# A change to a kernel

A Trainium2 kernel in raw Bass. Each change is traced through the code before it is run; then its result is given, and at the end why.

## The inputs

From the reference program:

~~~python
D_MODEL = 1024
BATCH = 1
SEQ = 512
DEPTH = 2
HEAD_DIM = 64
ROPE_DIM = HEAD_DIM // 4
ROPE_THETA = 500000.0
NORM_EPS = 1e-6
Q_BLOCK = 128
D_FF = 4 * D_MODEL
A_HEADS = 8
A_NOPE = HEAD_DIM - ROPE_DIM
A_KV_RANK = 256
IDX_HEADS = 8
IDX_DIM = 64
TOPK_MAX = 256
B_HEADS = 8
C_HEADS = 16
C_KV_GROUPS = 2
C_HPG = C_HEADS // C_KV_GROUPS
CMP_LEN = 32
CMP_STRIDE = 16
CMP_HIDDEN = 2 * HEAD_DIM
SEL_LEN = 64
SEL_N_MAX = 16
WINDOW = 512
N_BRANCH = 3
FORCE_SCORE = 1e4
AB_WIDTHS = (A_HEADS * HEAD_DIM, A_KV_RANK, ROPE_DIM, IDX_HEADS * IDX_DIM, IDX_DIM, IDX_HEADS,
             B_HEADS * HEAD_DIM, B_HEADS * HEAD_DIM, B_HEADS * HEAD_DIM, B_HEADS)
AB_IN = sum(AB_WIDTHS)
C_WIDTHS = (C_HEADS * HEAD_DIM,) + (C_KV_GROUPS * HEAD_DIM,) * 6 + (C_HEADS * N_BRANCH,)
C_IN = sum(C_WIDTHS)
MIX_WIDTH_AB = (A_HEADS + B_HEADS) * HEAD_DIM
MIX_WIDTH_C = C_HEADS * HEAD_DIM
N_EVEN = (DEPTH + 1) // 2
N_ODD = DEPTH // 2
DEPTH_2 = 1
CHUNK = 64
DA_HEADS = 4
DA_HEAD_DIM = 64
def setup_inputs(seed=0):
    out = dict(first_inputs(seed))
    for name, value in second_inputs(seed + 1).items():
        if name != "x":
            out[name + "_2"] = value
    return out
def setup_inputs(seed=0):
    import zlib
    import numpy as np
    out = dict(_drawn_inputs(seed))
    spreads = {}
    factors = {'a_kv_norm': 5.487,
     'a_kidx_norm': 2.954,
     'c_pe_k': 25.96,
     'c_pe_v': 5.017,
     'qn_g_2': 8.0,
     'kn_g_2': 5.425,
     'lam_q1_2': 5.761,
     'lam_k1_2': 5.164,
     'lam_q2_2': 10.753,
     'lam_k2_2': 2.804,
     'subln_g_2': 15.058,
     'sb_out_g_2': 13.511,
     'b_router_g_2': 21.704,
     'b_router_e_2': 23.264,
     'g_ffn_2': 5.74}
    for name, (base, spread) in spreads.items():
        noise = np.random.default_rng([zlib.crc32(name.encode()), seed]).standard_normal(out[name].shape)
        drawn = base * np.exp(spread * noise) if base else spread * noise
        out[name] = __import__('jax').numpy.asarray(drawn.astype(out[name].dtype))
    for name, factor in factors.items():
        out[name] = (out[name] * factor).astype(out[name].dtype)
    return out
~~~

## The kernel

This version passes the check below. Parts that the changes do not touch are left out, as marked.

~~~python
from contextlib import ExitStack
import collections
import numpy as np
import concourse.bass as bass
from concourse import mybir
from concourse.alu_op_type import AluOpType as ALU
F32 = mybir.dt.float32
I32 = mybir.dt.int32
U32 = mybir.dt.uint32
ACT = mybir.ActivationFunctionType
AX = mybir.AxisListType
P = 128
# ... lines 13 to 15 left out
HT = T // 2
NB = T // P
D_FF = 4096
FT = D_FF // P
# ... lines 20 to 48 left out
CH_2 = CH_M1 + 2 * FT
CH_2O = CH_2 + N_2
# ... lines 51 to 212 left out
        self.bank, self.filled, self.emptied = bank, filled, emptied
# ... lines 214 to 236 left out
def signals(k):
# ... lines 238 to 250 left out
    s.new("d_lg_done", "d_masked", "d_exp_done", "d_mixed", "d_t_done", "d_turned")
    s.new("z_done", "z_read", "z_read_w", "z_least", "z_log", "sp_ready", "later_done", "z_less", "a_ready", "o_normed")
def buffers(k):
# ... lines 254 to 265 left out
    k.bank = [k.stack.enter_context(nc.psum_tensor(f"bank{b}", [P, T], F32)).ap() for b in range(8)]
    k.ch6 = Channel(k.bank[6], k.s["filled6"], k.s["emptied6"])
    k.ch7 = Channel(k.bank[7], k.s["filled7"], k.s["emptied7"])
    k.channels = [k.ch6, k.ch7]
    k.turns = [Channel(k.bank[b], k.s[f"filled{b}"], k.s[f"emptied{b}"]) for b in (4, 5)]
# ... lines 271 to 273 left out
    k.m1 = [sb(f"first{q}", [P, HT], stack=k.dense) for q in range(2)]
    k.u3 = [sb(f"third{q}", [P, HT], stack=k.dense) for q in range(2)]
# ... lines 276 to 286 left out
        k.add = k.y[:, BV + 2:BV + 5, :]
# ... lines 288 to 311 left out
        k.us["co"] = quarters(sums, 3)
        k.xg = {n: sums[:, 2 * x:2 * x + 2, :].rearrange("p j t -> p (j t)").rearrange("p (l a n) -> p l a n", a=2, n=32)
                for x, n in enumerate("kv")}
        k.hid = sb("hid", [P, 4, 32], stack=st)
        k.hz = sb("hid_z", [P, 4, 32], stack=st)
        k.kc = sb("k_cmp", [P, 2, 32], stack=st)
        k.rep = sb("hid_rep", [P, 4, 32], stack=st)
        k.vcd = sb("v_cmp", [P, 4, HD], stack=st)
        k.pc = sb("p_cmp", [P, 8, 32], stack=st)
        k.pcT = sb("p_cmpT", [P, 2, P], stack=st)
        k.vcs = [k.yc[:, j, :].rearrange("p (j d) -> p j d", d=P) for j in (VC, SPARE)]
    with ExitStack() as st:
        soft_buffers(k, st)
        k.y2 = sb("y_2", [P, N_2, T], stack=st)
        k.nt = [sb(f"norm_root{b}", [P, T], stack=st) for b in range(2)]
        k.sg = sb("subln_s", [P, 1], stack=st)
        k.gq = sb("gq_s", [P, 1], stack=st)
        k.vsb = sb("v_sb", [P, NB, T], stack=st)
        k.vda = sb("v_da", [P, NB, T], stack=st)
        k.bf = sb("bias", [P, 4, T], stack=st)
        k.qsq = [v[:, m, :] for v in (k.vda, k.vsb) for m in range(4)]
        k.eda = sb("exps_da", [P, 4, T], stack=st)
# ... lines 334 to 340 stand in the diff
    k.scr = nc.dram_tensor("bias_scratch", [4, P * LV], F32, kind="Internal").ap()
def quarters(ap, n):
    return [ap[:, 2 * i:2 * i + 2, :].rearrange("p a (h t) -> p (a h) t", t=HT) for i in range(n)]
def exp_buffers(k, st):
    k.eb = k.sb("exps", [P, 6, T], stack=st)
    k.E = [k.eb[:, b, :] for b in range(6)]
def soft_buffers(k, st):
    exp_buffers(k, st)
    k.et = k.sb("expsT", [P, 2, T], stack=st)
    k.ET = [k.et[:, b, :] for b in range(2)]
    k.on2 = k.sb("o_tokens", [P, 2, T], stack=st)
    k.on = [k.on2[:, b, :].rearrange("p (b d) -> p b d", d=P) for b in range(2)]
def program(nc, t, cpack, vpack, out):
    with ExitStack() as stack:
        k = Core(nc, t, cpack, vpack, out, stack)
        signals(k)
        buffers(k)
        k.act_own, k.dve_own = Chain(k.s["act_chain"]), Chain(k.s["dve_chain"])
        tensor_program(k)
        scalar_program(k)
        vector_program(k)
        sync_program(k)
# ... lines 363 to 366 left out
DQ, DK, DV, SQ, SK, SV = 0, 4, 8, 12, 16, 20
# ... lines 368 to 373 left out
DA = [(h, b) for h in range(4) for b in range(NB)]
# ... lines 375 to 378 left out
def tensor_program(k):
# ... lines 380 to 390 left out
    pe_project(k, CH_2, N_2, "2", lambda: pe_fin_sums(k))
# ... lines 392 to 401 left out
    pe, s, ch = k.pe, k.s, k.ch7
# ... lines 403 to 414 left out
    pe, s, ch = k.pe, k.s, k.ch7
# ... lines 416 to 419 left out
def pe_fin_sums(k):
    pe, s, ch = k.pe, k.s, k.ch6
# ... lines 422 to 424 left out
    ch.end(pe.matmul(ch.bank, k.const("ones"), k.sumg, start=True, stop=True), "norm_a2")
OPENING = [c // 2 for c in (CH_AB, CH_ABO, CH_M0, CH_C, CH_CO, CH_M1, CH_2, CH_2O)]
def block_parts(k, n):
    at = {1: 0, 6: 2, 7: 4, 5: 6, 2: 1, 4: 3, 3: 5} if n in OPENING else {1: 0, 6: 1, 7: 2, 5: 3, 2: 4, 4: 5, 3: 6}
    first = 0 if n in LOW else 4 * (n % 2)
    return {p: k.bank[first + h // 2][:, h % 2 * HT:(h % 2 + 1) * HT] for p, h in at.items()}
LOW = range(CH_2 // 2, (CH_2 + N_2) // 2)
# ... lines 432 to 451 left out
def pe_block(k, c, tile, sums, at=None, order=(0, 1, 2, 3), mid=None, among=None):
# ... lines 453 to 456 left out
    part = block_parts(k, n)
# ... lines 458 to 463 left out
    if n % 2 and n not in LOW:
        for ch in k.channels:
# ... lines 466 to 470 left out
    four = [(part[1], a11, lambda j: tile(2 * j)[:, 0:HT]), (part[6], s2, lambda j: t2[:, j, :]),
            (part[7], a21, lambda j: tile(2 * j)[:, HT:T]), (part[5], s1, lambda j: t1[:, j, :])]
    if n in OPENING:
# ... lines 474 to 479 left out
        if mid is not None:
            mid()
        pe.wait_ge(s["first_out"], n + 1)
    else:
        for at, (bank, w, x) in enumerate(four):
# ... lines 485 to 489 left out
            if among is not None:
                among(at)
    pe_low(k, n, 2)
    for j in range(4):
        ins = pe.matmul(part[2], a12[:, j, :], tile(2 * j + 1)[:, 0:HT], start=j == 0, stop=j == 3)
    ins.then_inc(s["prod_done"], 1)
    if among is not None:
# ... lines 497 to 502 left out
    if among is not None:
# ... lines 504 to 507 left out
    for j in range(4):
        ins = pe.matmul(part[3], s4[:, j, :], tile(2 * j + 1)[:, HT:T], start=j == 0, stop=j == 3)
    ins.then_inc(s["prod_done"], 1)
def single_parts(k, n):
    part = block_parts(k, n)
    return part[1], part[6], part[7]
def pe_single(k, c, tile, sums):
# ... lines 515 to 518 left out
    if n % 2:
        for ch in k.channels:
# ... lines 521 to 523 left out
    for j in range(4):
        ins = pe.matmul(left, even[:, j, :], tile(2 * j)[:, 0:HT], start=j == 0, stop=j == 3)
    ins.then_inc(s["prod_done"], 1)
    for j in range(4):
        ins = pe.matmul(top, odd[:, j, :], tile(2 * j + 1)[:, 0:HT], start=j == 0, stop=j == 3)
# ... lines 529 to 532 left out
    for j in range(4):
        pe.matmul(bottom, odd[:, j, :], tile(2 * j + 1)[:, HT:T], start=False, stop=j == 3).then_inc(s["prod_done"], 1)
def pe_project(k, first, n, name, mid):
    for j in range(0, n, 2):
        pe_block(k, first + j, lambda kk: k.u[:, kk, :], k.us[name], None if j else PAIRS[name], mid=None if j else mid,
# ... lines 538 to 544 left out
def pe_out(k, first, name, order=(0, 1, 2, 3)):
    for j in range(0, N_O, 2):
        pe_block(k, first + j, lambda kk: k.u[:, kk, :], k.us[name], None if j else PAIRS[name], order)
def pe_mlp(k, first, layer, mid):
    pe, s = k.pe, k.s
    for i, (kind, q) in enumerate(MLP):
        for j in range(0, KT, 2):
            c = first + KT * i + j
            if kind == "up":
                start = i == 0 and j == 0
                pe_block(k, c, lambda kk: k.um[:, kk, :], k.us[f"m{layer}"], PAIRS[f"m{layer}"] if start else None, mid=mid if start else None)
# ... lines 556 to 563 left out
def pe_turn(k, ch, name, tiles):
    pe = k.pe
    pe.wait_ge(ch.emptied, ch.n)
    for m, src in enumerate(tiles):
        ins = pe.transpose(ch.bank[:, m * P:(m + 1) * P], src, k.const("ident"))
    ch.end(ins, name)
def pe_ab_prepare(k):
# ... lines 571 to 577 left out
    pe_turn(k, k.ch6, "w_idx", [y[:, MI, b * P:(b + 1) * P] for b in range(NB)])
    for b in range(NB):
        pe_turn(k, k.channels[(b + 1) % 2], ("v_fox", b), [y[:, BV + m, b * P:(b + 1) * P] for m in range(4)])
# ... lines 581 to 589 left out
    pe, y, ch = k.pe, k.y, k.ch7
# ... lines 591 to 595 left out
    pe, y, ch = k.pe, k.y, k.ch7
# ... lines 597 to 629 left out
    for step in range(len(SOFT) + 4):
# ... lines 631 to 653 left out
    pe, s, ch = k.pe, k.s, k.ch7
# ... lines 655 to 681 left out
def gate_rows(m, a, n, first=0):
    at = HD * a + 32 * (m % 2) + first
    return slice(at, at + n)
def pe_soft_turn(k, n):
    pe, s = k.pe, k.s
    kind, m, b = SOFT[n]
    for a in range(2):
# ... lines 689 to 693 left out
        e = k.E[(2 * n + a) % 6]
# ... lines 695 to 698 left out
    pe, s, ch = k.pe, k.s, k.ch6
# ... lines 700 to 709 left out
    pe, s, ch = k.pe, k.s, k.ch7
# ... lines 711 to 717 left out
def pe_c_among(k, i, part):
    pe, s, y = k.pe, k.s, k.yc
    turned = lambda ch, name, j: pe_turn(k, ch, name, [y[:, j, b * P:(b + 1) * P] for b in range(NB)])
# ... lines 721 to 751 left out
    ch = k.ch6
# ... lines 753 to 755 left out
    pe, s, ch = k.pe, k.s, k.ch6
# ... lines 757 to 766 left out
    for step in range(len(NSA) + 5):
# ... lines 768 to 810 left out
    pe, s, ch = k.pe, k.s, k.ch6
# ... lines 812 to 824 left out
    pe, ch = k.pe, k.ch7
# ... lines 826 to 830 left out
def pe_cmp_turn(k, m):
    pe, s, ch = k.pe, k.s, k.ch7
    flat = k.pc.rearrange("p a n -> p (a n)")
    pe.wait_ge(s["cmp_weights"], m + 1)
    pe.wait_ge(ch.emptied, ch.n)
    for h in range(2):
        ins = pe.transpose(ch.bank[:, h * P:(h + 1) * P], flat[:, h * P:(h + 1) * P], k.const("ident"))
    ch.end(ins, ("cmpT", m))
def pe_cmp_values(k, m):
    pe, s = k.pe, k.s
    pe.wait_ge(k.ch7.emptied, k.ch7.at["cmpT", m])
    pe.wait_ge(k.ch6.emptied, k.ch6.n)
    for b in range(NB):
        v = k.vcd[:, 2 * (b % 2):2 * (b % 2) + 2, :].rearrange("p a d -> p (a d)")
        pe.matmul(k.ch6.bank[:, b * P:(b + 1) * P], v, k.pcT[:, b // 2, :], start=b == 0, stop=False)
def pe_o_norm(k, t):
    pe, s, ch = k.pe, k.s, k.ch7
    n = len(k.square_free)
    pe.wait_ge(s["square_ready"], n + 1)
    pe.wait_ge(ch.emptied, ch.n)
    ch.end(pe.matmul(ch.bank, k.const("ones" if t < 4 else "pair_ones"), k.sqp[n % 2], start=True, stop=True), ("o2", t))
    k.square_free.append((ch.filled, ch.n))
# ... lines 853 to 860 stand in the diff
        t = 2 * (i - 1) + (part == 5)
        ch = k.channels[t % 2]
# ... lines 863 to 876 stand in the diff
    if 0 <= step - 2 < len(DA):
        pe_da_turn(k, step - 2)
    if 0 <= step - 3 < len(DA):
        pe_da_values(k, step - 3)
    if 0 <= step - 4 < len(DA) and DA[step - 4][1] == NB - 1:
# ... lines 882 to 899 stand in the diff
    pe, s = k.pe, k.s
    h, b = DA[n]
    if n:
# ... lines 903 to 910 stand in the diff
                  start=True, stop=True).then_inc(s["d_lg_done"], 1)
# ... lines 912 to 921 stand in the diff
        ins = pe.transpose(ch.bank[:, j * P:(j + 1) * P], e[:, j * P:(j + 1) * P], k.const("ident"))
    ins.then_inc(s["d_t_done"], 1)
def pe_da_values(k, n):
    pe, s, ch = k.pe, k.s, k.ch7
    h, b = DA[n]
    pe.wait_ge(s["d_turned"], n + 1)
    pe.wait_ge(ch.emptied, ch.n)
    for j in range(b + 1):
        ins = pe.matmul(ch.bank[:, 0:P], k.ET[n % 2][:, j * P:(j + 1) * P], k.vda[:, j, h * P:(h + 1) * P],
                        start=j == 0, stop=j == b)
    ch.end(ins, ("da", n))
def pe_da_store(k, n):
    pe, ch = k.pe, k.ch7
    h, b = DA[n]
    pe.wait_ge(ch.emptied, ch.n)
    for j in range(NB):
        ins = pe.transpose(ch.bank[:, j * P:(j + 1) * P], k.on[h % 2][:, j, :], k.const("ident"))
    ch.end(ins, ("da_store", h))
SB_AT = {0: (0, 0), 1: (1, 0), 3: (1, 3 * P), 2: (2, 0)}
SB_BLOCKS = ((0,), (1, 3), (2,))
SB_IN, SB_BACK = (1, 2, 0), (2, 1, 0)
SB_HEADS = 8
SP_MOST = 30.0
O_SQUARE = (0, 1, 2, 3, 4, 5, 7, 9)
SB_STEPS = O_SQUARE[-1] + 2
def sb_block(tiles, j, first=0):
    g, at = SB_AT[j]
# ... lines 949 to 955 stand in the diff
        if step - 1 in O_SQUARE:
            pe_o_norm(k, O_SQUARE.index(step - 1))
        if step >= 3 and step % 2 and step - 2 < SB_HEADS:
            pe_sb_values(k, (step - 3) // 2)
def pe_sb_logits(k, n):
    pe, s, y = k.pe, k.s, k.y2
    m, a = divmod(n, 2)
    r = slice(a * HD, (a + 1) * HD)
    for g in SB_IN:
        if n and g == 2:
            pe.wait_ge(s["z_read_w"], n)
        elif n:
            pe.wait_ge(s["z_read"], 2 * n if g == 0 else 2 * n - 1)
        for j in SB_BLOCKS[g]:
            ins = pe.matmul(sb_block(k.bank, j), y[r, SK + m, j * P:(j + 1) * P], y[r, SQ + m, j * P:T], start=True, stop=True)
        ins.then_inc(s["z_done"], 1)
def pe_sb_later(k, n):
    pe, s = k.pe, k.s
    sp, banks = k.plus[n % 2], k.bank[3:6]
    for i, g in enumerate(SB_BACK):
        pe.wait_ge(s["sp_ready"], 3 * n + (3 if g == 0 else 2))
# ... lines 977 to 983 left out
def pe_sb_values(k, m):
    pe, s, ch = k.pe, k.s, k.ch6
    pe.wait_ge(s["a_ready"], 3 * (2 * m + 2))
    pe.wait_ge(ch.emptied, ch.n)
    for j in range(NB):
        for a in range(2):
            ins = pe.matmul(ch.bank[a * HD:(a + 1) * HD, j * P:T], k.vsb[:, j, m * P + a * HD:m * P + (a + 1) * HD],
                            sb_block(k.z[(2 * m + a) % 4], j), start=j == 0, stop=j == 3)
    ch.end(ins, ("sb", m))
def scalar_program(k):
# ... lines 994 to 1013 left out
    act_sum(k, CH_2 - N_O, 4, k.u, None)
    act_project(k, CH_2, N_2, k.y2, lambda: act_fin_roots(k))
# ... lines 1016 to 1018 left out
def act_inputs(k, dst, gain, tiles):
    g = k.gfa if gain is None else k.vec(gain)
# ... lines 1021 to 1024 left out
    act.wait_ge(s["sums_ready"], 7 * nth + (max(1, i - 2) if i >= 2 else 0))
    act.activation(k.sqp[i % 2], k.x[:, t, :], ACT.Square).then_inc(s["sum_square"], 1)
def act_first(k, c, dst):
    act, s, n = k.act, k.s, c // 2
    act.wait_ge(s["prod_done"], 7 * n + 2)
    act.copy(dst, block_parts(k, n)[1]).then_inc(s["first_out"], 1)
def act_square(k, src):
    n, act = k.squares, k.act
    if n >= 2:
        act.wait_ge(*k.square_free[n - 2])
    act.activation(k.sqp[n % 2], src, ACT.Square).then_inc(k.s["square_ready"], 1)
    k.squares += 1
def act_root(k, name, ch, src, dst, n):
    act = k.act
    act.wait_ge(ch.filled, ch.at[name])
    act.activation(dst, src, ACT.Ln, bias=k.eps[0:dst.shape[0]], scale=1.0 / n).then_inc(ch.emptied, 1)
    act.wait_ge(ch.emptied, ch.at[name])
    act.activation(dst, dst, ACT.Exp, scale=-0.5).then_inc(k.s["root_ready"], 1)
    k.roots += 1
    k.root_at[name] = k.roots
def act_take(k, ch, name, dst, src):
    k.act.wait_ge(ch.filled, ch.at[name])
# ... lines 1047 to 1054 stand in the diff
        if first == CH_C:
            act_c_among(k, j // 2)
        if first == CH_2:
            act_2_among(k, j // 2)
def act_fin_roots(k):
    act, s, ch = k.act, k.s, k.ch7
    log, mean = k.rt
    act.wait_ge(ch.filled, ch.at["norm_fin"])
    act.activation(log, ch.bank, ACT.Ln, bias=k.eps, scale=1.0 / D).then_inc(ch.emptied, 1)
    act.wait_ge(ch.emptied, ch.at["norm_fin"])
    act.activation(mean, log, ACT.Exp, scale=-1.0).then_inc(s["fin_log"], 1)
    act.wait_ge(k.ch6.emptied, k.ch6.at["norm_a2"])
    act.activation(mean, mean, ACT.Ln, bias=k.eps, scale=1.0 / D).then_inc(s["fin_log"], 1)
    act.wait_ge(s["fin_sum"], 1)
    act.activation(k.rs, mean, ACT.Exp, scale=-0.5).then_inc(s["root_ready"], 1)
    k.root_at["norm_a2"] = k.roots + 1
    act.activation(k.sums, log, ACT.Exp, scale=-0.5).then_inc(s["root_ready"], 1)
    k.root_at["norm_fin"] = k.roots = k.roots + 2
def act_sum(k, first, nth, dst, gain):
    act, s = k.act, k.s
    for i in range(N_O // 2):
        c = first + 2 * i
        n = c // 2
        act_first(k, c, k.m1[n % 2])
        for t, at in ((2 * i + 1, 1), (2 * i, 2)):
            act.wait_ge(s["combined"], 2 * n + at)
            if dst is not None:
# ... lines 1082 to 1091 left out
def act_mlp(k, first, layer, root):
    act, s = k.act, k.s
    for i, (kind, q) in enumerate(MLP[:-1]):
        for j in range(0, KT, 2):
# ... lines 1096 to 1098 left out
            act_first(k, c, k.rc[0][:, 0:HT] if kind == "up" else k.m1[c // 2 % 2])
# ... lines 1100 to 1105 left out
def act_ab_prepare(k):
# ... lines 1107 to 1117 left out
    for b in (0, 2):
        act_take(k, k.ch7, ("v_fox", b), k.vb[:, b, :], k.ch7.bank)
    act_take(k, k.ch7, "ki", k.kd[:, 3, :], k.ch7.bank)
def act_index(k):
    act, s = k.act, k.s
    n = 0
    for m in range(4):
        if m in (1, 2):
            act_take(k, k.ch7, ("k_dsa", m - 1), k.kd[:, m - 1, :], k.ch7.bank)
        for b in (1, 2, 3):
            for a in range(2):
# ... lines 1129 to 1132 left out
                act.activation(k.E[n % 6][:, 0:w], k.bank[2 + n % 4][:, 0:w], ACT.Relu).then_inc(s["idx_read"], 1)
                n += 1
def wide_tile(k, n, b, a):
    return k.E[(2 * n + a) % 6][:, 0:P * (b + 1)]
# ... lines 1137 to 1149 left out
def act_soft(k):
    act, s = k.act, k.s
    for step in range(len(SOFT) + 4):
        m, at = divmod(step, 4)
        if 1 <= m <= 4 and at == 0:
            act_take(k, k.ch7, ("row", m - 1, 1), k.row[m - 1][:, T:LV], k.ch7.bank[:, 0:LV - T])
        if m in (1, 2) and at == 1:
            act_take(k, k.ch7, ("k_dsa", m + 1), k.kd[:, m + 1, :], k.ch7.bank)
        if m < 4 and at == 3:
            act_take(k, k.ch7, ("v_dsa", m), k.vd[:, m, :], k.ch7.bank)
# ... lines 1160 to 1168 left out
        if m < 4 and at == 3:
            if m == 3:
                act.wait_ge(s["row_out"], 16)
            act_take(k, k.ch7, ("row", m, 0), k.row[m][:, 0:T], k.ch7.bank)
        n = step - 4
        if 0 <= n < len(SOFT) and SOFT[n][2] == NB - 1:
            kind, m, b = SOFT[n]
            act_take(k, k.ch7, ("store", kind, m), k.u[:, m + (4 if kind == "fox" else 0), :], k.ch7.bank)
def act_c_among(k, i):
# ... lines 1178 to 1181 left out
    if i == 4:
        for x in range(2):
            act_take(k, k.ch7, f"tokens{x}", k.vcs[x].rearrange("p j d -> p (j d)"), k.ch7.bank)
# ... lines 1185 to 1191 left out
    act, s, ch, x = k.act, k.s, k.ch6, k.xg[n]
# ... lines 1193 to 1202 left out
def act_nsa(k):
    act, s = k.act, k.s
    for step in range(len(NSA) + 5):
# ... lines 1206 to 1214 left out
        if m < 8 and at == 4:
            act_take(k, k.ch7, ("cmpT", m), k.pcT.rearrange("p h q -> p (h q)"), k.ch7.bank[:, 0:2 * P])
        n = step - 4
        if 0 <= n < len(NSA) and n % 8 == 7:
            act_take(k, k.ch6, ("nsa", n // 8), k.u[:, n // 8, :], k.ch6.bank)
def nsa_weights_free(k, eng, n):
    m, x, b = NSA[n]
    if b == 0 and m and x == 0:
        eng.wait_ge(k.s["c_weighed"], m)
    if b == 0 and m and x == 1:
        eng.wait_ge(k.ch6.filled, k.ch6.at["nsa", m - 1])
def act_nsa_turned(k, n):
    act, s = k.act, k.s
    m, x, b = NSA[n]
    nsa_weights_free(k, act, n)
    for a in range(2):
        act.wait_ge(s["c_t_done"], 2 * n + a + 1)
        act.copy(k.ceT[x][a][:, 0:b + 1, b * P:(b + 1) * P],
                 k.bank[4 + a][:, 0:P * (b + 1)].rearrange("p (j t) -> p j t", t=P)).then_inc(s[f"c_turned{a}"], 1)
def act_2_among(k, i):
    act, s, y = k.act, k.s, k.y2
    if i == 1:
        act.wait_ge(s["lam_dot"], 1)
        act.activation(k.small[:, 400:402], k.small[:, 400:402], ACT.Exp).then_inc(s["lam_exp"], 1)
    if 1 <= i <= 4:
        act.wait_ge(s["scaled"], SCALED["2"] + 2 * i)
        for t in (2 * i - 2, 2 * i - 1):
            act.activation(k.qsq[t], y[:, t, :], ACT.Square).then_inc(s["qk_square"], 1)
        for t in (2 * i - 2, 2 * i - 1):
# ... lines 1244 to 1260 stand in the diff
        w = P * (DA[n][1] + 1)
        if n >= 2:
            act.wait_ge(k.ch7.filled, k.ch7.at["da", n - 2])
        act.wait_ge(s["d_t_done"], n + 1)
        act.copy(k.ET[n % 2][:, 0:w], k.ch6.bank[:, 0:w]).then_inc(s["d_turned"], 1)
def act_da_weights(k, step):
    act = k.act
    n = step - 3
    if 0 <= n < len(DA):
        h, b = DA[n]
        if b == 0 and h >= 2:
            act.wait_ge(k.ch7.filled, k.ch7.at["da_store", h - 2])
        act_take(k, k.ch7, ("da", n), k.on[h % 2][:, b, :], k.ch7.bank[:, 0:P])
    n = step - 4
    if 0 <= n < len(DA) and DA[n][1] == NB - 1:
        act_take(k, k.ch7, ("da_store", DA[n][0]), k.bf[:, DA[n][0], :], k.ch7.bank)
    if step < len(DA):
        act_exps(k, step, DA[step][1], "d_masked", "d_exp_done", da_tile)
# ... lines 1279 to 1293 stand in the diff
    for step in range(SB_STEPS):
        if step < SB_HEADS:
            act_sb_logs(k, step)
        if 0 <= step - 1 < SB_HEADS:
            act_sb_weights(k, step - 1)
        if step >= 3 and step % 2 and step - 2 < SB_HEADS:
            act_take(k, k.ch6, ("sb", (step - 3) // 2), k.u[:, 4 + (step - 3) // 2, :], k.ch6.bank)
        if step - 1 in O_SQUARE:
            t = O_SQUARE.index(step - 1)
            if t >= 2:
                k.act.wait_ge(k.s["o_normed"], t - 1)
            act_root(k, ("o2", t), k.ch7, k.ch7.bank, k.nt[t % 2], P if t < 4 else HD)
        if step in O_SQUARE:
            t = O_SQUARE.index(step)
            ch, name = (k.ch7, ("da_store", t)) if t < 4 else (k.ch6, ("sb", t - 4))
            k.act.wait_ge(ch.emptied, ch.at[name])
            act_square(k, o_source(k, t))
def act_sb_logs(k, n):
    act, s = k.act, k.s
    if n >= 4:
        act.wait_ge(k.ch6.filled, k.ch6.at["sb", (n - 4) // 2])
# ... lines 1315 to 1320 stand in the diff
            act.wait_ge(s["z_least"], 3 * n + i + 1)
            exp_at = k.act_own.link(act.activation(sp, sp, ACT.Exp))
        if i:
            sp = k.plus[n % 2][SB_IN[i - 1]]
            act.wait_ge(k.act_own.sem, exp_at - (1 if i < len(SB_IN) else 0))
            act.activation(sp, sp, ACT.Ln, bias=1.0).then_inc(s["z_log"], 1)
def act_sb_weights(k, n):
    act, s = k.act, k.s
    for i, g in enumerate(SB_BACK):
        z = k.z[n % 4][g]
        act.wait_ge(s["z_less"], 3 * n + i + 1)
        act.activation(z, z, ACT.Exp).then_inc(s["a_ready"], 1)
def vector_program(k):
    dve, s = k.dve, k.s
    k.pairs = 0
    dve.memset(k.eps, EPS).then_inc(s["eps_ready"], 1)
    dve.wait_ge(s["gains_in"], 16)
    dve.tensor_tensor(k.gfa, k.vec("g_fin"), k.vec("g_a2"), ALU.mult).then_inc(s["eps_ready"], 1)
    for j in range(4):
        dve.wait_ge(s["u_ready"], 2 * (j + 1))
        dve_input_sums(k, lambda t: k.u[:, t, :], k.us["ab"], j)
        if j == 0:
            dve_weights(k, 0)
        dve_square_sums(k, 0, j)
    dve_project(k, CH_AB, N_AB, k.y, "norm_a0")
    dve.wait_ge(s["vecs_in"], 16)
    dve.wait_ge(s["tables_in"], 16)
    dve_ab_prepare(k)
    dve_index(k)
    dve_soft(k)
    dve_sum(k, CH_ABO, 1, k.um, "m0", 8)
    dve_mlp(k, CH_M0, 0, "norm_m0")
    dve_sum(k, CH_C - N_O, 2, k.u, "c", 16)
    dve_project(k, CH_C, N_C, k.yc, "norm_a1")
    dve_nsa(k)
    dve_sum(k, CH_CO, 3, k.um, "m1", 24)
# ... lines 1357 to 1363 stand in the diff
    dve, s, n = k.dve, k.s, c // 2
    if c >= N_CH or n in SINGLE:
        return
    before = 4 * pairs_before(n)
    a11, a12 = halves(k.ring[c % RING])
    a21, a22 = halves(k.ring[(c + 1) % RING])
    s1, s2, s4 = k.ws[n % 2]
    if n >= 2:
        dve.wait_ge(s["prod_done"], 7 * (n - 1))
    dve.wait_ge(s[f"ring_in{c % RING}"], 16 * (c // RING + 1))
    dve.wait_ge(s[f"ring_in{(c + 1) % RING}"], 16 * ((c + 1) // RING + 1))
    dve.tensor_tensor(s1, a21, a22, ALU.add).then_inc(s["ws_ready"], 1)
    dve.wait_ge(s["ws_ready"], before + 1)
    dve.tensor_tensor(a21, a11, a21, ALU.subtract).then_inc(s["ws_ready"], 1)
    dve.tensor_tensor(s2, s1, a11, ALU.subtract).then_inc(s["ws_ready"], 1)
    dve.wait_ge(s["ws_ready"], before + 3)
    dve.tensor_tensor(s4, a12, s2, ALU.subtract).then_inc(s["ws_ready"], 1)
def dve_input_sums(k, tile, sums, j):
    dve, s, n = k.dve, k.s, 4 * k.pairs
    t1, t2, t4 = (t[:, j, :] for t in sums)
    even, odd = tile(2 * j), tile(2 * j + 1)
    dve.tensor_tensor(t1, even[:, HT:T], even[:, 0:HT], ALU.subtract).then_inc(s["us_ready"], 1)
    dve.wait_ge(s["us_ready"], n + 1)
    dve.tensor_tensor(even[:, HT:T], odd[:, HT:T], even[:, HT:T], ALU.subtract).then_inc(s["us_ready"], 1)
    dve.tensor_tensor(t2, odd[:, HT:T], t1, ALU.subtract).then_inc(s["us_ready"], 1)
    dve.wait_ge(s["us_ready"], n + 3)
    dve.tensor_tensor(t4, odd[:, 0:HT], t2, ALU.subtract).then_inc(s["us_ready"], 1)
    k.pairs += 1
def dve_square_sums(k, nth, j):
    dve, s = k.dve, k.s
    for i in (2 * j, 2 * j + 1):
        if i:
            dve.wait_ge(s["sum_square"], KT * nth + i + 1)
            if i > 1:
                dve.wait_ge(s["sums_ready"], 7 * nth + i - 1)
            dve.tensor_tensor(k.sums, k.sqp[0] if i == 1 else k.sums, k.sqp[i % 2], ALU.add).then_inc(s["sums_ready"], 1)
            if nth == 4:
                dve.wait_ge(s["sum_square_g"], i + 1)
# ... lines 1402 to 1422 stand in the diff
    if mid is not None:
        mid()
    dve.wait_ge(s["prod_done"], 7 * n + 6)
    k.first_at = own.link(dve.tensor_tensor(first[:, 0:HT], first[:, 0:HT], part[2], ALU.add))
    dve.tensor_tensor(second[:, 0:HT], u3, part[4], ALU.add).then_inc(s["combined"], 1)
def dve_last_output(k, c, first):
    dve, s, n = k.dve, k.s, c // 2
    dve.wait_ge(k.dve_own.sem, k.first_at)
    dve.wait_ge(s["prod_done"], 7 * n + 7)
    dve.tensor_tensor(first[:, HT:T], first[:, HT:T], block_parts(k, n)[3], ALU.add).then_inc(s["combined"], 1)
def dve_single(k, c, first):
    dve, s, n = k.dve, k.s, c // 2
    left, top, bottom = single_parts(k, n)
    dve.wait_ge(s["first_out"], n + 1)
    dve.wait_ge(s["prod_done"], 7 * n + 7)
    dve.tensor_tensor(first[:, HT:T], first[:, 0:HT], bottom, ALU.add).then_inc(s["combined"], 1)
    dve.wait_ge(s["combined"], 2 * n + 1)
    dve.tensor_tensor(first[:, 0:HT], first[:, 0:HT], top, ALU.add).then_inc(s["combined"], 1)
def dve_take(k, ch, name, dst, src):
    k.dve.wait_ge(ch.filled, ch.at[name])
    k.dve.tensor_copy(dst, src).then_inc(ch.emptied, 1)
def dve_project(k, first, n, y, name):
    dve, s = k.dve, k.s
    for j in range(0, n, 2):
# ... lines 1447 to 1456 stand in the diff
            dve_c_sooner(k, j // 2)
        if c // 2 in SINGLE:
            dve_single(k, c, y[:, j, :])
            dve.wait_ge(s["root_ready"], k.root_at[name])
            dve.wait_ge(s["combined"], 2 * (c // 2) + 2)
# ... lines 1462 to 1471 stand in the diff
        if name == "norm_a2" and j == 6:
            dve_fin(k)
        if name == "norm_a2" and j == 10:
            dve.wait_ge(s["bias_in"], 64)
            k.bias_at = k.dve_own.link(dve.tensor_tensor(k.bf, k.bf, k.const("chunked").unsqueeze(1).to_broadcast([P, 4, T]), ALU.add))
def dve_scaled(k, tile, queries):
    if queries:
        ins = k.dve.scalar_tensor_tensor(tile, tile, SCALE, k.rs, ALU.mult, ALU.mult)
    else:
        ins = k.dve.tensor_tensor(tile, tile, k.rs, ALU.mult)
    ins.then_inc(k.s["scaled"], 1)
def dve_fin_mean(k):
    dve, s, ch = k.dve, k.s, k.ch6
    log, mean = k.rt
    dve.wait_ge(s["fin_log"], 1)
    dve.wait_ge(ch.filled, ch.at["norm_a2"])
    dve.tensor_tensor(mean, mean, ch.bank, ALU.mult).then_inc(ch.emptied, 1)
    dve.wait_ge(s["fin_log"], 2)
    dve.tensor_tensor(mean, mean, log, ALU.add).then_inc(s["fin_sum"], 1)
def dve_fin(k):
    dve = k.dve
    for t in range(KT):
        k.dve_own.link(dve.scalar_tensor_tensor(k.x[:, t, :], k.x[:, t, :], k.vec("g_fin")[:, t:t + 1], k.sums, ALU.mult, ALU.mult))
def dve_add(k, c, j):
    dve, s, own, n = k.dve, k.s, k.dve_own, c // 2
    part, u2, u3 = block_parts(k, n), k.m1[n % 2], k.u3[n % 2]
    first, second = k.x[:, j, :], k.x[:, j + 1, :]
    top, bottom = slice(0, HT), slice(HT, T)
    dve.wait_ge(s["first_out"], n + 1)
    dve.wait_ge(own.sem, own.link(dve.tensor_tensor(first[:, top], first[:, top], u2, ALU.add)))
    dve_shared(k, c, u2)
    a = own.link(dve.tensor_tensor(first[:, bottom], first[:, bottom], u2, ALU.add))
    dve.wait_ge(s["shared"], 2 * pairs_before(n) + 2)
    b = own.link(dve.tensor_tensor(second[:, bottom], second[:, bottom], u3, ALU.add))
    d = own.link(dve.tensor_tensor(second[:, top], second[:, top], u3, ALU.add))
# ... lines 1507 to 1509 left out
    e = own.link(dve.tensor_tensor(second[:, bottom], second[:, bottom], part[5], ALU.add))
# ... lines 1511 to 1513 left out
    dve.tensor_tensor(second[:, top], second[:, top], part[4], ALU.add).then_inc(s["combined"], 1)
# ... lines 1515 to 1528 left out
def dve_sum_norm(k, j, nth, u, name, u_at):
    if name is not None:
# ... lines 1531 to 1533 left out
def dve_mlp(k, first, layer, name):
    dve, s = k.dve, k.s
    behind = None
    for i, (kind, q) in enumerate(MLP[:-1]):
        for j in range(0, KT, 2):
            c = first + KT * i + j
            dve_weights(k, c + 2)
            if behind is not None:
# ... lines 1542 to 1545 left out
            if kind == "up":
                dve.wait_ge(s["h_ready"], FT * layer + KT * q + j)
                dve_outputs(k, c, *k.rc)
# ... lines 1549 to 1567 left out
def dve_ab_prepare(k):
# ... lines 1569 to 1583 left out
    for b in (1, 3):
        dve_take(k, k.ch6, ("v_fox", b), k.vb[:, b, :], k.ch6.bank)
# ... lines 1586 to 1601 left out
def dve_index(k):
# ... lines 1603 to 1605 left out
    for m in range(4):
        if m < 3:
            dve_rope(k, k.ch6, ("aqi", m + 1), k.y[:, AQI + m + 1, :])
        for b in (1, 2, 3):
            for a in range(2):
# ... lines 1611 to 1614 left out
                dve.scalar_tensor_tensor(acc, k.E[n % 6][:, 0:P * (b + 1)], k.wsc[:, b, 2 * m + a:2 * m + a + 1], acc,
# ... lines 1616 to 1618 left out
def dve_masks(k, n, b, mask, done, read, free, scale, tile=wide_tile, logits=logits_bank):
    dve, s, w = k.dve, k.s, P * (b + 1)
    neg, total, inv = soft_columns(k, n)
    for a in range(2):
        if free is not None:
# ... lines 1624 to 1641 left out
    for step in range(len(SOFT) + 4):
# ... lines 1643 to 1711 left out
def dve_c_later(k, i):
# ... lines 1713 to 1715 left out
    if i == 4:
        dve_take(k, k.ch6, ("hid", "v"), flat(k.hid[:, 2:4, :]), k.ch6.bank[:, 0:64])
        dve_take(k, k.ch6, ("hid", "k"), flat(k.hid[:, 0:2, :]), k.ch6.bank[:, 0:64])
# ... lines 1719 to 1754 left out
    for step in range(len(NSA) + 5):
# ... lines 1756 to 1804 left out
    dve.wait_ge(own.sem, own.link(dve.tensor_tensor(by_head(sm), by_head(sm), k.gt[:, :, 6 * m:6 * m + 4:3], ALU.mult)))
    dve.tensor_tensor(pc, pc, sm.unsqueeze(2).to_broadcast([P, 8, 32]), ALU.mult).then_inc(s["cmp_weights"], 1)
def dve_2_sooner(k, i):
    dve, s, y, own = k.dve, k.s, k.y2, k.dve_own
    if i == 1:
        lam, lt = k.small[:, 400:404], k.ET[0][:, 0:P]
        lv = k.vec("lam").rearrange("p (s x) -> p s x", s=2)
        dve.wait_ge(own.sem, own.link(dve.tensor_tensor(lt, lv[:, 0, :], lv[:, 1, :], ALU.mult)))
        dve.tensor_reduce(lam[:, 0:2], lt.rearrange("p (s x) -> p s x", s=2), AX.X, ALU.add).then_inc(s["lam_dot"], 1)
        own.link(dve.tensor_scalar(k.sg, k.vec("subln"), 1.0 - LAMBDA_INIT, None, ALU.mult))
        k.gains_at = own.link(dve.tensor_scalar(k.gq, k.vec("g_qn"), SCALE, None, ALU.mult))
    if i == 2:
        lam = k.small[:, 400:404]
        dve.wait_ge(s["lam_exp"], 1)
        dve.wait_ge(own.sem, own.link(dve.tensor_tensor(lam[:, 2:3], lam[:, 0:1], lam[:, 1:2], ALU.subtract)))
        k.lam_at = own.link(dve.tensor_scalar(lam[:, 3:4], lam[:, 2:3], LAMBDA_INIT, None, ALU.add))
        dve.wait_ge(own.sem, k.gains_at)
    if 2 <= i <= 5:
        for t in (2 * i - 4, 2 * i - 3):
            dve.wait_ge(s["root_ready"], k.root_at["qk", t])
            gain = k.gq if t < 4 else k.vec("g_kn")
            dve.scalar_tensor_tensor(y[:, DQ + t, :], y[:, DQ + t, :], gain[:, 0:1], k.nt[t % 2], ALU.mult, ALU.mult).then_inc(s["qk_normed"], 1)
# ... lines 1827 to 1850 stand in the diff
    neg, total, inv = soft_columns(k, n)
    e0, e1 = da_tile(k, n, b, 0), da_tile(k, n, b, 1)
    dve.wait_ge(s["d_exp_done"], 2 * n + 2)
    dve.wait_ge(own.sem, own.link(dve.reciprocal(inv, total)))
    dve.wait_ge(own.sem, own.link(dve.tensor_tensor(inv[:, 1:2], inv[:, 1:2], k.small[:, 403:404], ALU.mult)))
    dve.wait_ge(own.sem, own.link(dve.tensor_scalar(e1, e1, inv[:, 1:2], None, ALU.mult)))
    dve.scalar_tensor_tensor(e0, e0, inv[:, 0:1], e1, ALU.mult, ALU.subtract).then_inc(s["d_mixed"], 1)
def dve_sb(k):
    for step in range(SB_STEPS):
# ... lines 1860 to 1865 stand in the diff
            dve_sb_plus(k, step, 0)
            dve_sb_plus(k, step, 1)
        if back:
            dve_sb_less(k, step - 1, 1)
        if head:
            dve_sb_plus(k, step, 2)
        if back:
            dve_sb_less(k, step - 1, 2)
        if step - 2 in O_SQUARE:
            dve_o_norm(k, O_SQUARE.index(step - 2))
    dve_o_norm(k, KT - 1)
def dve_sb_least(k, n):
    dve, s, own = k.dve, k.s, k.dve_own
    z, strict = k.z[n % 4], k.const("strict")
    if n >= 2:
        dve.wait_ge(s["later_done"], 3 * (n - 1))
    if n >= 4:
        dve.wait_ge(k.ch6.filled, k.ch6.at["sb", (n - 4) // 2])
    for g in SB_IN:
        if g == 2:
            dve.wait_ge(s["z_done"], 3 * n + 2)
            own.link(dve.tensor_tensor(z[2][:, 0:P], k.bank[2][:, 0:P], strict, ALU.add))
# ... lines 1888 to 1917 left out
def sync_program(k):
# ... lines 1919 to 1921 left out
    for c in range(N_CH):
# ... lines 1923 to 1938 left out
        if c == CH_ABO + RING - 1:
            sp.wait_ge(s["combined"], CH_ABO)
            for r in range(2):
                for h in range(2):
                    sp.dma_start(k.wuk[r][h], t["w_uk"][:, r, h * HT:(h + 1) * HT]).then_inc(s["wu_in"], 16)
# ... lines 1944 to 1961 left out
        if c == CH_2 + RING:
# ... lines 1963 to 1983 left out
    k.S = k.sqp[1].rearrange("p (b t) -> p b t", b=NB)
# ... lines 1985 to 2058 left out
def load_piece(k, e, i):
    j, n = LANDS[e, i]
    landed, before = piece_in(k, j)
    k.sp.dma_start(k.w[j], k.t["experts"][e, i // 2, :, i % 2 * PIECE:(i % 2 + 1) * PIECE]).then_inc(landed, 16)
def load_two(k, e, i):
    j, n = LANDS[e, i]
    landed, before = piece_in(k, j)
# ... lines 2066 to 2071 left out
def wait_piece(k, e, i):
    j, n = LANDS[e, i]
    landed, before = piece_in(k, j)
    k.pe.wait_ge(landed, before + 16 * n)
# ... lines 2076 to 2110 left out
def moe_tensor(k):
# ... lines 2112 to 2114 left out
    before = k.hN[:, 0:n_b + NE]
# ... lines 2116 to 2119 left out
    pe.matmul(k.bank[1][:, 0:n_b + NE], k.const("ones"), before, start=True, stop=False)
# ... lines 2121 to 2135 left out
    pe, s, ch = k.pe, k.s, k.ch7
# ... lines 2137 to 2428 left out
def dve_route(k):
# ... lines 2430 to 2441 left out
    before = k.hN[:, 0:(NB + 1) * NE].rearrange("p (b e) -> p b e", e=NE)
    dve.memset(k.xgat, 0.0)
    own.link(dve.memset(before[:, 0, :], 0.0))
# ... lines 2445 to 2478 left out
    dve.wait_ge(own.sem, own.link(dve.tensor_copy(before[:, 1, :], mf[:, 0, :])))
    for b in range(1, NB - 1):
        dve.wait_ge(own.sem, own.link(dve.tensor_tensor(before[:, b + 1, :], before[:, b, :], mf[:, b, :], ALU.add)))
    dve.tensor_tensor(before[:, NB, :], before[:, NB - 1, :], mf[:, NB - 1, :], ALU.add).then_inc(s["counted_in"], 1)
# ... lines 2483 to 2582 left out
    act.activation(o, k.bank[5], ACT.Copy, scale=mt[:, 2:3]).then_inc(s["f_act"], 1)
# ... lines 2584 to 2614 left out
~~~

## The check

Each version is built for the chip and then run in the instruction-level simulator with its race detector on. The run must end, and the outputs must be finite and agree with the reference within bounds. A version can fail by a data race, a semaphore race, a deadlock, NaN or inf, wrong values, a read of memory that it has not written, or a refusal by the build. The simulator fills memory that was never written with NaN and refuses most reads of bytes that still belong to an earlier tile. The race detector takes semaphore waits and drains, with what follows from them, as order. Queue order serves between TensorE's matmuls and transposes, except in the row-tile case below; on another engine it does not order a compute instruction's write after an earlier compute instruction's read, whatever the distance. It also counts as data races, when nothing orders them, two engines on one PSUM bank and 32-partition quadrant, reads included; two matmuls from different row tiles of one tiling mode into one bank and quadrant; and two Pool instructions in which different Q7 cores both read or both write the same 16 partitions, the cores being counted from each operand's start partition. A wait on an engine's compute instruction covers its earlier compute instructions. Most reads of SBUF or PSUM bytes last written under another tensor's name are refused, padding included.

## Change 1, to the kernel above

~~~diff
--- before.py
+++ after.py
@@ -334,7 +334,7 @@
         k.us["2"] = quarters(k.eb, 3)
         k.us["2o"] = (quarters(k.vda, 2) + quarters(k.bf, 2))[0:3]
         k.plus = [(k.y2[:, q, :], k.y2[:, 2 + q, :], k.y2[:, 4, 2 * P * q:2 * P * (q + 1)]) for q in range(2)]
-        k.z = [(k.y2[:, 5 + q, :], k.y2[:, (9, 10, 11, SV)[q], :], k.y2[:, SV + 1 + q // 2, 2 * P * (q % 2):2 * P * (q % 2 + 1)])
+        k.z = [(k.y2[:, 5 + q, :], k.y2[:, 9 + q, :] if q < 3 else k.E[0], k.E[1 + q // 2][:, 2 * P * (q % 2):2 * P * (q % 2 + 1)])
                for q in range(4)]
     k.hscr = nc.dram_tensor("h_tokens", [2 * T, D // 2], F32, kind="Internal").ap()
     k.yscr = nc.dram_tensor("y_pairs", [4 * T, D // 2], F32, kind="Internal").ap()
@@ -853,8 +853,7 @@
 DA_STEPS = len(DA) + 4
 DA_FIRST = 6
 def da_at(i, third):
-    n = 3 * (i - DA_FIRST) + third - 2
-    return n if 0 <= n < len(DA) else None
+    return 3 * (i - DA_FIRST) + third
 def pe_2_among(k, i, part):
     pe, s, y = k.pe, k.s, k.y2
     if 1 <= i <= 4 and part in (3, 5):
@@ -863,14 +862,12 @@
         pe.wait_ge(s["qk_square"], t + 1)
         pe.wait_ge(ch.emptied, ch.n)
         ch.end(pe.matmul(ch.bank, k.const("pair_ones"), k.qsq[t], start=True, stop=True), ("qk", t))
+    if part in (1, 3, 5) and i >= DA_FIRST:
+        pe_da_step(k, da_at(i, part // 2))
     if i == DA_FIRST and part in (1, 3):
         pe.wait_ge(s["scaled"], SCALED["2"] + SQ)
         for b in (0, 1) if part == 1 else (2, 3):
-            pe_turn(k, k.turns[b % 2], ("v_da", b), [y[:, DV + m, b * P:(b + 1) * P] for m in range(4)])
-    if part in (1, 3, 5):
-        step = da_at(i, part // 2)
-        if step is not None:
-            pe_da_step(k, step)
+            pe_turn(k, k.channels[b % 2], ("v_da", b), [y[:, DV + m, b * P:(b + 1) * P] for m in range(4)])
 def pe_da_step(k, step):
     if step < len(DA):
         pe_da_logits(k, step)
@@ -882,18 +879,14 @@
         pe_da_store(k, step - 4)
 def pe_da_rest(k):
     pe, s, y = k.pe, k.s, k.y2
-    pe_da_step(k, len(DA))
+    pe_da_step(k, len(DA) + 2)
     pe.wait_ge(s["scaled"], SCALED["end"])
     pe.wait_ge(s["d_masked"], 2 * len(DA))
-    for b in (0, 1):
-        pe_turn(k, k.turns[b], ("v_sb", b), [y[:, SV + m, b * P:(b + 1) * P] for m in range(4)])
-    pe_da_step(k, len(DA) + 1)
-    for b in (2, 3):
-        pe_turn(k, k.turns[b % 2], ("v_sb", b), [y[:, SV + m, b * P:(b + 1) * P] for m in range(4)])
-    pe_da_step(k, len(DA) + 2)
+    pe.wait_ge(s["d_turned"], len(DA))
+    pe_sb_logits(k, 0)
     pe_da_step(k, len(DA) + 3)
-    for ch in k.turns:
-        pe.wait_ge(ch.emptied, ch.n)
+    for b in range(NB):
+        pe_turn(k, k.channels[b % 2], ("v_sb", b), [y[:, SV + m, b * P:(b + 1) * P] for m in range(4)])
 def da_bank(k, a):
     return k.bank[4 + a]
 def pe_da_logits(k, n):
@@ -903,8 +896,6 @@
         pe.wait_ge(s["d_masked"], 2 * n)
     else:
         pe.wait_ge(s["qk_normed"], 8)
-        for ch in k.turns:
-            pe.wait_ge(ch.emptied, ch.n)
     for a in range(2):
         r = slice(a * HD, (a + 1) * HD)
         pe.matmul(da_bank(k, a)[:, 0:P * (b + 1)], k.y2[r, DQ + h, b * P:(b + 1) * P], k.y2[r, DK + h, 0:P * (b + 1)],
@@ -912,10 +903,9 @@
 def pe_da_turn(k, n):
     pe, s, ch = k.pe, k.s, k.ch6
     h, b = DA[n]
+    pe.wait_ge(ch.emptied, ch.n)
     if n:
         pe.wait_ge(s["d_turned"], n)
-    else:
-        pe.wait_ge(ch.emptied, ch.n)
     pe.wait_ge(s["d_mixed"], n + 1)
     e = k.eda[:, 2 * n % 4, :]
     for j in range(b + 1):
@@ -949,7 +939,7 @@
     return tiles[g][:, at + P * (first - j) if first else at:at + T - P * j]
 def pe_sb(k):
     for step in range(SB_STEPS):
-        if step < SB_HEADS:
+        if 0 < step < SB_HEADS:
             pe_sb_logits(k, step)
         if 0 <= step - 1 < SB_HEADS:
             pe_sb_later(k, step - 1)
@@ -1047,8 +1037,6 @@
     k.act.copy(dst, src).then_inc(ch.emptied, 1)
 def act_project(k, first, n, y, root):
     for j in range(0, n, 2):
-        if first == CH_2 and da_at(j // 2 - 1, 2) is not None:
-            act_da_turned(k, da_at(j // 2 - 1, 2) - 2)
         act_first(k, first + j, y[:, j, 0:HT])
         if j == 0:
             root()
@@ -1244,17 +1232,13 @@
             if t >= 2:
                 act.wait_ge(s["qk_normed"], t - 1)
             act_root(k, ("qk", t), k.channels[t % 2], k.channels[t % 2].bank, k.nt[t % 2], HD)
-    if i == DA_FIRST:
-        for b in range(NB):
-            act_take(k, k.turns[b % 2], ("v_da", b), k.vda[:, b, :], k.turns[b % 2].bank)
-    before = da_at(i - 1, 2)
-    if before is not None:
-        act_da_weights(k, before)
-    for third in range(2):
-        step = da_at(i, third)
-        if step is not None:
-            act_da_turned(k, step - 2)
-            act_da_weights(k, step)
+    if i >= DA_FIRST:
+        for third in range(3):
+            if i == DA_FIRST and third < 2:
+                for b in (2 * third, 2 * third + 1):
+                    act_take(k, k.channels[b % 2], ("v_da", b), k.vda[:, b, :], k.channels[b % 2].bank)
+            act_da_turned(k, da_at(i, third) - 2)
+            act_da_weights(k, da_at(i, third))
 def act_da_turned(k, n):
     act, s = k.act, k.s
     if 0 <= n < len(DA):
@@ -1279,15 +1263,7 @@
 def da_tile(k, n, b, a):
     return k.eda[:, (2 * n + a) % 4, 0:P * (b + 1)]
 def act_da_rest(k):
-    act_da_turned(k, len(DA) - 3)
-    act_da_weights(k, len(DA) - 1)
-    act_da_turned(k, len(DA) - 2)
-    act_da_weights(k, len(DA))
-    for b in (0, 1):
-        act_take(k, k.turns[b], ("v_sb", b), k.vsb[:, b, :], k.turns[b].bank)
-    act_da_turned(k, len(DA) - 1)
-    for step in (1, 2, 3):
-        act_da_weights(k, len(DA) + step)
+    act_da_weights(k, len(DA) + 2)
 def o_source(k, t):
     return k.bf[:, t, :] if t < 4 else k.u[:, t, :]
 def act_sb(k):
@@ -1315,6 +1291,8 @@
     for g in (1, 0):
         act.wait_ge(s["z_done"], 3 * n + SB_IN.index(g) + 1)
         act.copy(k.z[n % 4][g], k.bank[g]).then_inc(s["z_read"], 1)
+    if n == 0:
+        act_da_weights(k, len(DA) + 3)
     for i in range(len(SB_IN) + 1):
         if i < len(SB_IN):
             sp = k.plus[n % 2][SB_IN[i]]
@@ -1357,7 +1335,6 @@
     dve_mlp(k, CH_M1, 1, "norm_m1")
     dve_sum(k, CH_2 - N_O, 4, k.u, "2", 32)
     dve_project(k, CH_2, N_2, k.y2, "norm_a2")
-    dve_da_rest(k)
     dve_sb(k)
     dve_sum(k, CH_2O, 5, None, None, 40)
 def dve_weights(k, c):
@@ -1402,21 +1379,21 @@
                 if i > 1:
                     dve.wait_ge(s["sums_ready_g"], i - 1)
                 dve.tensor_tensor(k.sumg, k.sqg[0] if i == 1 else k.sumg, k.sqg[i % 2], ALU.add).then_inc(s["sums_ready_g"], 1)
-def dve_shared(k, c, one):
+def dve_shared(k, c, one, between=None):
     dve, s, n = k.dve, k.s, c // 2
     part, u2, u3 = block_parts(k, n), k.m1[n % 2], k.u3[n % 2]
     dve.wait_ge(s["first_out"], n + 1)
     dve.wait_ge(s["prod_done"], 7 * n + 2)
     dve.tensor_tensor(u2, one, part[6], ALU.add).then_inc(s["shared"], 1)
+    if between is not None:
+        between()
     dve.wait_ge(s["shared"], 2 * pairs_before(n) + 1)
     dve.wait_ge(s["prod_done"], 7 * n + 4)
     dve.tensor_tensor(u3, u2, part[7], ALU.add).then_inc(s["shared"], 1)
-def dve_outputs(k, c, first, second, mid=None, early=None):
+def dve_outputs(k, c, first, second, mid=None, between=None):
     dve, s, own, n = k.dve, k.s, k.dve_own, c // 2
     part, u2, u3 = block_parts(k, n), k.m1[n % 2], k.u3[n % 2]
-    dve_shared(k, c, first[:, 0:HT])
-    if early is not None:
-        early()
+    dve_shared(k, c, first[:, 0:HT], between)
     own.link(dve.tensor_tensor(first[:, HT:T], u2, part[5], ALU.add))
     dve.wait_ge(s["shared"], 2 * pairs_before(n) + 2)
     own.link(dve.tensor_tensor(second[:, HT:T], u3, part[5], ALU.add))
@@ -1447,10 +1424,12 @@
         c = first + j
         dve_weights(k, c + 2)
         mid = (lambda: dve_fin_mean(k)) if name == "norm_a2" and j == 0 else None
-        early = None
+        between = None
+        steps = name == "norm_a2" and j // 2 >= DA_FIRST
         if name == "norm_a2" and j:
             dve_2_sooner(k, j // 2)
-            early = lambda: dve_da_step(k, da_at(j // 2, 0))
+        if steps:
+            between = lambda: dve_da_masks(k, da_at(j // 2, 0))
             mid = lambda: dve_da_step(k, da_at(j // 2, 1))
         if name == "norm_a1":
             mid = lambda: dve_c_later(k, j // 2)
@@ -1462,10 +1441,14 @@
             for half in (slice(HT, T), slice(0, HT)):
                 dve.tensor_tensor(y[:, j, half], y[:, j, half], k.rs[:, half], ALU.mult).then_inc(s["scaled"], 1)
             continue
-        dve_outputs(k, c, y[:, j, :], y[:, j + 1, :], mid, early)
+        dve_outputs(k, c, y[:, j, :], y[:, j + 1, :], mid, between)
+        if steps:
+            dve_da_masks(k, da_at(j // 2, 2))
         dve.wait_ge(s["root_ready"], k.root_at[name])
         dve.wait_ge(s["combined"], 2 * (c // 2) + 1)
         dve_scaled(k, y[:, j + 1, :], first == CH_2 and SQ <= j < SK)
+        if steps:
+            dve_da_mix(k, da_at(j // 2, 1))
         dve_last_output(k, c, y[:, j, :])
         dve.wait_ge(s["combined"], 2 * (c // 2) + 2)
         dve_scaled(k, y[:, j, :], first == CH_2 and SQ <= j < SK)
@@ -1827,24 +1810,24 @@
     if i == DA_FIRST:
         dve.wait_ge(own.sem, k.bias_at)
         dve.wait_ge(own.sem, k.lam_at)
-    dve_da_step(k, da_at(i - 1, 2))
+    if i > DA_FIRST:
+        dve_da_mix(k, da_at(i - 1, 2))
 def dve_da_step(k, step):
-    if step is None:
-        return
+    dve_da_masks(k, step)
+    dve_da_mix(k, step - 1)
+def dve_da_masks(k, step):
     if step < len(DA):
         h, b = DA[step]
         free = (k.s["d_t_done"], step - 1, 0) if step >= 2 else None
         dve_masks(k, step, b, k.bf[:, h, T - P * (b + 1):T], "d_lg_done", "d_masked", free, 1.0, da_tile, da_logits)
-    if 0 <= step - 1 < len(DA):
-        dve_da_mix(k, step - 1)
 def da_logits(k, n, a):
     return da_bank(k, a)
-def dve_da_rest(k):
-    dve_da_step(k, len(DA) - 1)
-    dve_da_step(k, len(DA))
-    for b in (2, 3):
-        dve_take(k, k.turns[b % 2], ("v_sb", b), k.vsb[:, b, :], k.turns[b % 2].bank)
+def dve_v_sb(k):
+    for b in range(NB):
+        dve_take(k, k.channels[b % 2], ("v_sb", b), k.vsb[:, b, :], k.channels[b % 2].bank)
 def dve_da_mix(k, n):
+    if n >= len(DA):
+        return
     dve, s, own = k.dve, k.s, k.dve_own
     h, b = DA[n]
     w = P * (b + 1)
@@ -1860,6 +1843,8 @@
         head, back = step < SB_HEADS, 0 <= step - 1 < SB_HEADS
         if head:
             dve_sb_least(k, step)
+        if step == 0:
+            dve_v_sb(k)
         if back:
             dve_sb_less(k, step - 1, 0)
         if head:
~~~

### Trace

1. The hunks in order.
   - `k.z`: part 1 of q=3 moves from y2[SV] to `k.E[0]`; part 2 of every q moves from y2[SV+1..2] to E[1], E[2].
   - `da_at`: 3*(i-6)+third, no None.
   - `pe_2_among`: the DA step runs before the v_da turns, which use ch6/ch7 instead of banks 4, 5.
   - `pe_da_rest`: step 18, waits, `pe_sb_logits(k, 0)`, step 19, then v_sb turns on ch6/ch7.
   - `pe_da_logits`: the turn waits go. `pe_da_turn`: waits on ch6.emptied always. `pe_sb`: logits start from head 1.
   - ACT: thirds 0..2 all run inside block i; the hook before `act_first` goes; step 19 moves into `act_sb_logs(0)`.
   - DVE: `between` hook in `dve_shared`; masks and mixes split; `dve_v_sb` after `dve_sb_least(0)`.

2. Step count. N_2 gives blocks i=0..11, since y2 reaches SV+3=23. Blocks 6..11 give steps 0..17; `pe_da_rest` gives 18 and 19. DA has 16 entries and DA_STEPS is 20, so each step appears once. `pe_da_step` guards its step-2, step-3 and step-4 stages, and logits have `step < len(DA)`. `dve_da_masks` skips 16 and 17; `dve_da_mix` returns at n >= 16. Smallest mix index is 0, from `dve_da_step(1)` at i=6. No negative index arises.

3. First trip, i=6: is everything ready a block earlier? Logits(0) waits `qk_normed` 8, finished by `dve_2_sooner(5)`, one DVE iteration earlier. `dve_2_sooner(6)` waits `bias_at` and `lam_at` before masks(0). v_da needs scaled SCALED+12, the tiles of blocks 0..5. b=0 goes to ch6 and b=1 to ch7; ACT takes both in third 0 before exps(0). b=2, 3 follow at part 3, after `ch.emptied`; ACT takes them in third 1. Turn(0) at part 5 waits ch6.emptied, so v_da 2 has left bank 6. `k.vda` also held squares in `qsq`; their PE reads precede the turns, and ACT waits for the turn. Closed.

4. Middle trip, block i with s=3(i-6). Can `between` deadlock? DVE passes prod 7n+2 and then needs logits(s), which PE issues at part 1, after two products. PE there needs d_masked 2s, masks(s-1), done after the previous `dve_outputs`. Turn(s-2) needs d_mixed s-1: mix(s-2)=mix(da_at(i-1,1)), done before the previous `dve_last_output`. Masks(s) waits d_t_done s-1, that same turn. It closes.

5. Part 3 of the same trip: logits(s+1) needs masks(s), done in `between`; turn(s-1) needs mix(s-1), done in `dve_2_sooner(i)`. DVE then runs `mid`: masks(s+1), mix(s), before its wait on prod 7n+6. Part 5 needs precisely those two for logits(s+2) and turn(s). Masks(s+2) stands after `dve_outputs`; its wait d_t_done s+1 is met by part 5. The exact call sites of `among` lie partly in omitted lines, but the printed loop has `among(at)` beside each early product.

6. ACT in that trip: `act_first` precedes the thirds, so DVE has first_out. Third 0: turned(s-2), take da(s-3), exps(s) after masks(s). Third 1 has exps(s+1) after `mid`; third 2 has turned(s) after part 5 and exps(s+2). DVE's mix(s+1) wants exps(s+1), third 1; mix(s+2) in the next `dve_2_sooner` wants third 2. None needs ACT to have entered `act_first(i+1)`. A head's store makes PE wait for take da(step-3), which ACT does before that step's exps. No cycle.

7. Slot reuse: eda has four tiles, (2n+a)%4. Masks(n) waits d_t_done n-1, so turn(n-2) and mix(n-2) are complete, e1 included. ET[n%2] is guarded by `ch7.filled` at da n-2. Bank 6 is rewritten only after d_turned n. `k.on[h%2]` waits da_store h-2. Banks 4 and 5 carry only logits now, so dropping the turn waits removes nothing needed.

8. Last trip, i=11: steps 15, 16, 17. ACT ends with turned(15) and take da 14. PE step 18 does values(15) with d_turned 16, after ch7 empties. ACT's rest, weights(18), takes da 15. PE waits scaled end, d_masked 32, d_turned 16, then writes head 0's logits into banks 0..2. Scaled end follows the DVE reads of the last block, and ACT's first reads through first_out. Both blocks of bank 1 use the same rows 0..63.

9. Does head 0's early start overwrite live data? ACT copies to y2[9] and y2[5], DVE writes E[1], and the plus tiles are y2[0], [2], [4]. DQ and DK were last read by logits(15), before d_masked 32; y2[9] by the v_da turns. SV tiles 20..23 are still unread by v_sb, but k.z no longer includes them. E holds `us["2"]`, read by the projection; z_done comes later on the TensorEngine, whose matmuls the Trainium skill says complete in order. E[0] is 512 wide and the part-2 pieces 256, matching `P*j` widths 512, 384+128 and 256. One tensor `exps` keeps its name.

10. Can step 19 and v_sb stall? Store(3) waits for da 15. v_sb 1 on ch7 waits for the da_store 3 take, which ACT does straight after the z copies, before any z_least wait. z_done has all its increments before store(3). DVE finishes `dve_sb_least(0)`, then takes v_sb 0..3. ACT's later z_least waits are met already. Writing bf[:, 3] follows all masks. emptied7 is raised by ACT, then by DVE, ordered through PE's waits. v_sb 0 reuses bank 6 after d_turned 16.

11. `pe_sb_values(0)` reads vsb without a named wait. Its a_ready comes from `dve_sb_less(0)`, later on DVE than all four copies, so that chain covers v_sb 3; ch6.emptied covers 0..2. `pe_sb_later(0)` uses banks 3..5, free after d_masked and scaled end. Head 1 logits wait z_read and z_read_w. `dve_add` calls `dve_shared` with the default None.

12. Forecast: no fault is found. The riskiest access is head 0's z in reused y2 and E before v_sb is transposed; the move off SV closes it. What remains is the omitted call sites.

Verdict before the run: it passes the check (chance of passing: 83 in 100).

### Result

The version passed the check. It also gave the right result on a Trainium2 chip.

## Why change 1 passed

A near version failed with a data race:

~~~text
RaceCondition: Single-core race (core 0)
WRITE(y_2_64) without proper synchronization with prior op READ(y_2_64) which is PE instruction #4413, but this WRITE is only synchronized with PE instructions through #4406.
Prior Instruction I-5998 :  PE Matmult out=[dt.float32@bank6_set+128:[[512, 128], [1, 128]]] in=[dt.float32@consts_13_set:[[5005, 128], [1, 128]], dt.float32@y_2_64_set+10752:[[12288, 128], [1, 128]]] start_tensor_calc=True stop_tensor_calc=True is_transpose=True tile_size=(128, 128) tile_position=(0, 0) 
[cut]
~~~

From that version to this one:

~~~diff
--- before.py
+++ after.py
@@ -335,5 +335,5 @@
         k.us["2o"] = (quarters(k.vda, 2) + quarters(k.bf, 2))[0:3]
         k.plus = [(k.y2[:, q, :], k.y2[:, 2 + q, :], k.y2[:, 4, 2 * P * q:2 * P * (q + 1)]) for q in range(2)]
-        k.z = [(k.y2[:, 5 + q, :], k.y2[:, (9, 10, 11, SV)[q], :], k.y2[:, SV + 1 + q // 2, 2 * P * (q % 2):2 * P * (q % 2 + 1)])
+        k.z = [(k.y2[:, 5 + q, :], k.y2[:, 9 + q, :] if q < 3 else k.E[0], k.E[1 + q // 2][:, 2 * P * (q % 2):2 * P * (q % 2 + 1)])
                for q in range(4)]
     k.hscr = nc.dram_tensor("h_tokens", [2 * T, D // 2], F32, kind="Internal").ap()
~~~

Change 1 issues `pe_sb_logits(k, 0)` before the `("v_sb", b)` transposes. DVE can therefore write head 0's part-2 tile once `z_done` reaches 2, while the TensorEngine has yet to read tiles 20 to 23 of `y2`. The new `k.z` line keeps this right. Head 0's tiles are y2[5], y2[9] and the first half of E[1], none of them an SV tile. The other heads' tiles also leave SV.

The near version differs only in that line: its `k.z[0][2]` is y2[SV + 1]. The message's read at offset 10752 is 21 × 512, so tile 21, and its output bank6+128 is m = 1 of the b = 0 transpose. The printed part of the message does not name the writer. Likely it is the `z[2][:, 0:P]` add in `dve_sb_least`, whose wait is `z_done` at `3 * n + 2`. From the matmul that completes that count, one matmul, four store transposes and two v_sb transposes follow; 4406 + 7 = 4413, the id printed.

The earlier kernel had the same SV tiles in `k.z`, but `pe_da_rest` transposed v_sb and waited on each `ch.emptied` before `pe_sb`.

The rule comes from the check and the message: a write needs a wait that covers the earlier read on another engine. The change also ran correctly on the chip.

The trace in hindsight. The forecast was right. Step 9 decided it: the SV tiles "are still unread by v_sb, but k.z no longer includes them", which is the very conflict in the near version's message. Step 12 names the same access as the riskiest. The recounts agree: 20 steps with 18 and 19 in `pe_da_rest`, `d_masked` 32, `d_turned` 16, and part-2 pieces 256 wide. The result settles the doubt in steps 5 and 12 about the omitted call sites of `among`; steps 10 and 11 also lean on left-out DVE lines for `z_least` and `z_less`, the wait in front of `a_ready`.

To carry over. When a change starts a stage earlier and that stage writes scratch aliased onto old tiles, list the reads of those tiles that now come later, and check that the writer's wait count covers them or that the scratch has moved.
